# A change to a kernel

A Trainium2 kernel in raw Bass. Each change is traced through the code before it is run; then its result is given, and at the end why.

## The inputs

From the reference program:

~~~python
D_MODEL = 2048
BATCH = 1
SEQ = 256
DEPTH = 1
CHUNK = 64
Q_BLOCK = 128
MLA_HEADS = 16
QK_NOPE = 128
QK_ROPE = 64
V_HEAD = D_MODEL // MLA_HEADS
Q_LORA = 512
KV_LORA = 256
ROPE_THETA = 10000.0
CONV_CH = 1024
CONV_WIDTH = 31
MEM_LEN = 256
MEM_HEADS = 4
MEM_HEAD_DIM = D_MODEL // MEM_HEADS
D_FF = ((-(-8 * D_MODEL // 3)) + 255) // 256 * 256
N_IN = Q_LORA + KV_LORA + QK_ROPE + 2 * CONV_CH + 2 * D_MODEL
EPS = 1e-6
NEG_INF = -1e30
kernel_name = "hybrid_mla_conformer_gated_block"
_drawn_inputs = setup_inputs
def setup_inputs(seed: int = 0) -> dict:
    key = jax.random.key(seed)
    ks = jax.random.split(key, 32)
    f32 = jnp.float32
    L = DEPTH
    def w(k, shape, fan_in):
        return jax.random.normal(k, shape, f32) * (fan_in ** -0.5)
    def gain(k, shape):
        return 1.0 + 0.02 * jax.random.normal(k, shape, f32)
    def bias(k, shape):
        return 0.02 * jax.random.normal(k, shape, f32)
    x = jax.random.normal(ks[0], (BATCH, SEQ, D_MODEL), f32)
    mem = jax.random.normal(ks[1], (BATCH, MEM_LEN, D_MODEL), f32)
    offset = jax.random.randint(ks[2], (BATCH, 1), 0, 4096, dtype=jnp.int32)
    positions = (offset + jnp.arange(SEQ, dtype=jnp.int32)[None, :]).astype(jnp.int32)
    return {
        "x": x,
        "mem": mem,
        "positions": positions,
        "norm_mix": gain(ks[3], (L, D_MODEL)),
        "w_in": w(ks[4], (L, D_MODEL, N_IN), D_MODEL),
        "b_conv_in": bias(ks[5], (L, 2 * CONV_CH)),
        "norm_cq": gain(ks[6], (L, Q_LORA)),
        "w_uq": w(ks[7], (L, Q_LORA, MLA_HEADS * (QK_NOPE + QK_ROPE)), Q_LORA),
        "norm_ckv": gain(ks[8], (L, KV_LORA)),
        "w_ukv": w(ks[9], (L, KV_LORA, MLA_HEADS * (QK_NOPE + V_HEAD)), KV_LORA),
        "w_dw": w(ks[10], (L, CONV_WIDTH, CONV_CH), CONV_WIDTH),
        "b_dw": bias(ks[11], (L, CONV_CH)),
        "ln_conv_g": gain(ks[12], (L, CONV_CH)),
        "ln_conv_b": bias(ks[13], (L, CONV_CH)),
        "w_pw2": w(ks[14], (L, CONV_CH, D_MODEL), CONV_CH),
        "b_pw2": bias(ks[15], (L, D_MODEL)),
        "w_o": w(ks[16], (L, D_MODEL, D_MODEL), D_MODEL),
        "norm_cross": gain(ks[17], (L, D_MODEL)),
        "norm_mem": gain(ks[18], (L, D_MODEL)),
        "w_q_mem": w(ks[19], (L, D_MODEL, D_MODEL), D_MODEL),
        "w_kv_mem": w(ks[20], (L, D_MODEL, 2 * D_MODEL), D_MODEL),
        "w_o_mem": w(ks[21], (L, D_MODEL, D_MODEL), D_MODEL),
        "norm_ffn": gain(ks[22], (L, D_MODEL)),
        "w_gate": w(ks[23], (L, D_MODEL, D_FF), D_MODEL),
        "w_up": w(ks[24], (L, D_MODEL, D_FF), D_MODEL),
        "w_down": w(ks[25], (L, D_FF, D_MODEL), D_FF),
        "norm_final": gain(ks[26], (D_MODEL,)),
    }
def setup_inputs(seed=0):
    import zlib
    import numpy as np
    out = dict(_drawn_inputs(seed))
    spreads = {}
    factors = {'norm_mix': 6.791,
     'b_conv_in': 7.061,
     'norm_cq': 8.0,
     'norm_ckv': 8.0,
     'b_dw': 3.741,
     'ln_conv_g': 6.968,
     'ln_conv_b': 7.746,
     'b_pw2': 4.701,
     'norm_cross': 8.0,
     'norm_mem': 8.0,
     'norm_ffn': 4.021,
     'norm_final': 2.896}
    for name, (base, spread) in spreads.items():
        noise = np.random.default_rng([zlib.crc32(name.encode()), seed]).standard_normal(out[name].shape)
        drawn = base * np.exp(spread * noise) if base else spread * noise
        out[name] = __import__('jax').numpy.asarray(drawn.astype(out[name].dtype))
    for name, factor in factors.items():
        out[name] = (out[name] * factor).astype(out[name].dtype)
    return out
~~~

## The kernel

This version passes the check below. Parts that the changes do not touch are left out, as marked.

~~~python
import math
from contextlib import ExitStack
import numpy as np
import concourse.bass as bass
from concourse import mybir
F32 = mybir.dt.float32
F32R = mybir.dt.float32r
I32 = mybir.dt.int32
ACT = mybir.ActivationFunctionType
ALU = mybir.AluOpType
AX = mybir.AxisListType
ds = bass.ds
P = 128
TOK = 256
NB = TOK // P
D = 2048
DK = D // P
CH = 512
Q_LORA, KV_LORA, ROPE, NOPE, VH = 512, 256, 64, 128, 128
# ... lines 20 to 24 left out
FK = D_FF // P
EPS = 1e-6
# ... lines 27 to 31 left out
RING = 4
# ... lines 33 to 45 left out
T_G, T_H, T_I, T_J = 256, 288, 320, 496
T_END = 592
C_A, C_B, C_C, C_E, C_D, C_F, C_G, C_H, C_I, C_J = 0, 2, 6, 30, 38, 42, 46, 50, 54, 76
# ... lines 49 to 52 left out
Z_X, Z_CQ, Z_CKV, Z_F, Z_H, Z_J = 0, 8, 10, 12, 20, 28
R_X, R_CQ, R_CKV, R_MEM, R_LN, R_CROSS, R_FFN, R_FIN = range(8)
# ... lines 55 to 61 left out
def program(nc, x, memT, positions, vecs, w_in, w_uq, w_ukv, w_dwT, w_pw2, b_pw2, w_o, w_q_mem, w_kv_mem,
# ... lines 63 to 68 left out
    out_v = out.rearrange("o (b p) d -> (o p) b d", p=P)
    ctx = ExitStack()
    with ctx:
        def sb(stack, name, shape, dt=F32):
            return stack.enter_context(nc.sbuf_tensor(name, shape, dt))
        def sem(name):
            return ctx.enter_context(nc.semaphore(name))
        ident = sb(ctx, "ident", [P, P])
        ones = sb(ctx, "ones", [P, 1])
        vecT = sb(ctx, "vecT", [P, NVEC])
# ... lines 79 to 84 stand in the diff
        row_r = [sb(ctx, f"row_r{j}", [P, 4, TOK], F32R) for j in range(2)]
        key_h = row_r
        stage = sb(ctx, "stage", [P, NB, CH])
        junk = sb(ctx, "junk", [P, CH])
        inv_freq = sb(ctx, "inv_freq", [P, ROPE // 2])
        pos_i = sb(ctx, "pos_i", [P, NB], I32)
        pos_f = sb(ctx, "pos_f", [P, NB])
# ... lines 92 to 95 left out
        sq = sb(ctx, "sq", [P, 8, NB, 4])
        ssum = sb(ctx, "ssum", [P, 8, NB])
        mean_sq = sb(ctx, "mean_sq", [P, 8, NB])
        rfac = sb(ctx, "rfac", [P, 8, NB])
        half_rx = sb(ctx, "half_rx", [P, NB])
        minus_half = sb(ctx, "minus_half", [P, NB])
        table_out = sb(ctx, "table_out", [P, 1])
        negmax = sb(ctx, "negmax", [P, NB, 2])
        rowsum = sb(ctx, "rowsum", [P, NB, 2])
        rowinv = sb(ctx, "rowinv", [P, NB, 2])
# ... lines 106 to 111 stand in the diff
        mem_k = xs[:, :, :].rearrange("p b d -> p (b d)").rearrange("p (k t) -> p k t", t=TOK)
        sq_age = ExitStack()
        sqT = sb(sq_age, "sqT", [P, DK, TOK])
        sq_age.close()
        early = ExitStack()
        gates = sb(early, "gates", [P, NB, 2 * D])
        mixT = [sb(early, f"mixT{j}", [P, DK, TOK], F32R) for j in range(2)]
# ... lines 119 to 141 left out
        memV = sb(middle, "memV", [P, NB, D])
# ... lines 143 to 152 left out
        actT = [sb(late, f"actT{j}", [P, FK, TOK], F32R) for j in range(2)]
# ... lines 154 to 157 left out
        acc = ctx.enter_context(nc.psum_tensor("acc", [P, NB, CH], F32))
        tp = ctx.enter_context(nc.psum_tensor("tp", [P, 2, CH], F32))
# ... lines 160 to 165 left out
        tile_done = sem("tile_done")
        acc0_full = sem("acc0_full")
# ... lines 168 to 172 left out
        square_sum = sem("square_sum")
        ms_ready = sem("ms_ready")
        r_ready = sem("r_ready")
# ... lines 176 to 185 left out
        sums_step = sem("sums_step")
# ... lines 187 to 206 left out
            ("m_norm", "m_turned", "m_out", "m_pv", "o_hi", "o_done"))
        key_hi, key_lo, val_hi, val_lo, m_out_hi = (sem(n) for n in
            ("key_hi", "key_lo", "val_hi", "val_lo", "m_out_hi"))
        x_new, x_turned, x_gained, x_hi_out, x_lo_out = (sem(n) for n in
            ("x_new", "x_turned", "x_gained", "x_hi_out", "x_lo_out"))
        silu_done, act_turned, act_hi_out, act_lo_out = (sem(n) for n in
            ("silu_done", "act_turned", "act_hi_out", "act_lo_out"))
# ... lines 214 to 219 stand in the diff
                vecT[:, ROW[name] + k:ROW[name] + k + 1]
        def cols(start, n):
            return slice(start, start + n) if isinstance(start, int) else ds(start, n)
        flat = "p f b j -> p (f b j)"
        wdw_raw = ln_tok[:, 0, 0:CT * TAPS].rearrange("p (j w) -> p j w", w=TAPS)
        def mem_rows(g):
            return (row_r, 2 * g) if g < 2 else (mixT, 2 * g)
# ... lines 227 to 230 left out
        def _(sp):
            def tile(base, t, src, kt, n, ahead=0):
                s = t % RING
                if ahead >= 0 and not (isinstance(base, int) and base + t < RING):
                    sp.wait_ge(lo_done, base + (t + ahead - RING + 1))
                dst = raw[:, s, 0:kt * n].rearrange("p (k n) -> p k n", k=kt)
                sp.dma_start(dst, src).then_inc(raw_full[s], 16)
            def x_piece(lo, hi, done):
                sp.dma_start(xs[:, :, lo:hi], x_v[:, :, lo:hi]).then_inc(done, 16)
# ... lines 240 to 249 left out
            with sp.Fori(0, 2) as i:
                col_a = sp.snap(i * CH + COL_U)
                col_g = sp.snap(i * CH + (COL_U + CONV_CH))
# ... lines 253 to 255 left out
            with sp.Fori(0, PAIRS) as i:
                col_gate = sp.snap(i * CH + COL_G)
                col_uq = sp.snap(i * UQ)
                col_ukv = sp.snap(i * CH)
# ... lines 260 to 265 left out
            for w_v, n_chunks, n_tiles, first in ((wkv_v, 8, 8, T_E), (wpw_v, 4, 4, T_D), (wo_v, 4, 8, T_F),
                                                  (wq_v, 4, 8, T_G), (wom_v, 4, 8, T_H)):
                with sp.Fori(0, n_chunks) as i:
                    col = sp.snap(i * CH)
                    for t in range(n_tiles):
                        tile(i * n_tiles + first, t, w_v[:, 2 * t:2 * t + 2, ds(col, CH)], 2, CH)
            with sp.Fori(0, D_FF // CH) as i:
                col = sp.snap(i * CH)
                for t in range(16):
                    w_v, k = (wg_v, t) if t < 8 else (wu_v, t - 8)
                    tile(i * 16 + T_I, t, w_v[:, 2 * k:2 * k + 2, ds(col, CH)], 2, CH)
            with sp.Fori(0, 4) as i:
                col = sp.snap(i * CH)
                for t in range(24):
# ... lines 280 to 295 stand in the diff
                for b in range(NB):
                    if first and not (isinstance(chunk, int) and chunk == 0):
                        pe.wait_ge(acc_free[b], chunk)
                    for k in range(kt):
                        hi = lhs[0][:, k0 + k, b * P:(b + 1) * P]
                        lo = lhs[1][:, k0 + k, b * P:(b + 1) * P]
# ... lines 302 to 308 stand in the diff
                    if last and b == 0:
                        ins.then_inc(acc0_full, 1)
                ins.then_inc(tile_done, 1)
            def turn_group(q, bank, blocks):
                if not (isinstance(q, int) and q == 0):
                    pe.wait_ge(turned_out[bank], q)
                for j, src in enumerate(blocks):
                    ins = turn(tp[:, bank, j * P:(j + 1) * P], src, ident[:, :])
# ... lines 317 to 325 left out
            def keep_busy(n):
                for _ in range(n):
                    mm(ov[:, 0:P], ident[:, :], ident[:, :], start=True, stop=True)
            def head_products():
                def passes(a, w, k, first, end):
                    for b in range(NB):
                        ins = mm(acc[:, b, :], mixT[a][:, k, b * P:(b + 1) * P], w[:, 0, k * CH:(k + 1) * CH],
                                 start=first, stop=end)
# ... lines 334 to 336 left out
                passes(0, w_hi, 0, True, False)
                pe.wait_ge(hi_done, 1)
                passes(0, w_hi, 1, False, False)
                pe.wait_ge(turned_out[0], 1)
                passes(1, w_hi, 0, False, False)
# ... lines 342 to 345 left out
                passes(0, w_lo, 1, False, False).then_inc(tile_done, 1)
# ... lines 347 to 366 left out
            for t in range(8, 16):
                pos = t - 8
                pe.wait_ge(lo_done, t + 1)
                for b in range(NB):
                    if pos == 0:
                        pe.wait_ge(acc_free[b], 1)
                    for k in range(2):
                        n = COL_U - COL_KV
                        hi = mixT[0][:, 2 * pos + k, b * P:(b + 1) * P]
                        lo = mixT[1][:, 2 * pos + k, b * P:(b + 1) * P]
                        o = acc[:, b, 0:n]
                        whi = w_hi[:, t % RING, k * n:(k + 1) * n]
                        wlo = w_lo[:, t % RING, k * n:(k + 1) * n]
# ... lines 380 to 382 left out
                    if pos == 7 and b == 0:
                        ins.then_inc(acc0_full, 1)
                ins.then_inc(tile_done, 1)
# ... lines 386 to 456 left out
            def kv_products(base, chunk):
                pe.wait_ge(lo_done, base + 12)
                pe.wait_ge(acc_free[0], chunk)
                for h in range(2):
                    o = acc[:, 0, h * TOK:(h + 1) * TOK]
                    at = slice(h * (NOPE + VH), h * (NOPE + VH) + NOPE)
                    for k in range(2):
                        hi, lo = (ckvT[j][:, k, :] for j in range(2))
                        whi, wlo = w_hi[:, (10 + k) % RING, at], w_lo[:, (10 + k) % RING, at]
# ... lines 466 to 468 left out
                ins.then_inc(acc0_full, 1)
                pe.wait_ge(acc_free[1], chunk)
                for b in range(NB):
                    o = acc[:, 1, b * 2 * VH:(b + 1) * 2 * VH]
                    for k in range(2):
                        hi, lo = (ckvT[j][:, k, b * P:(b + 1) * P] for j in range(2))
                        whi, wlo = (w[:, (10 + k) % RING, 0:CH].rearrange("p (h d) -> p h d", h=2)[:, :, NOPE:]
# ... lines 476 to 479 left out
                        if b == 1:
                            ins.then_inc(tile_done, 1)
            def tile_products(base, t, pos, n_tiles, lhs, k0, kt, n, chunk):
                s = t % RING
                first, last = pos == 0, pos == n_tiles - 1
                pe.wait_ge(lo_done, base + (t + 1))
                for b in range(NB):
                    if first:
                        pe.wait_ge(acc_free[b], chunk)
                    for k in range(kt):
                        hi = lhs[0][:, k0 + k, b * P:(b + 1) * P]
                        lo = lhs[1][:, k0 + k, b * P:(b + 1) * P]
# ... lines 492 to 495 left out
                    if last and b == 0:
                        ins.then_inc(acc0_full, 1)
                ins.then_inc(tile_done, 1)
# ... lines 499 to 563 left out
            def mem_attention(t, h, q):
                if t == 0:
                    turn_stage(q, 2 * h + 2 * (S_G + 1))
                if t == 1:
# ... lines 568 to 571 left out
                    for b in range(NB):
                        for k in range(4):
                            o = sc[:, 0, b * TOK:(b + 1) * TOK]
                            hi, lo = (memqT[j][:, k, b * P:(b + 1) * P] for j in range(2))
# ... lines 576 to 588 left out
                if t == 4:
# ... lines 590 to 593 left out
                    for g, bank in enumerate((ov, xt)):
                        for m in range(2):
                            for kb in range(2):
                                o = bank[:, m * TOK:(m + 1) * TOK]
                                at = slice((2 * g + m) * P, (2 * g + m + 1) * P)
                                mm(o, val_h[1][:, kb, at], probs_mT[0][:, kb, :], start=kb == 0, stop=False)
                                mm(o, val_h[0][:, kb, at], probs_mT[1][:, kb, :], start=False, stop=False)
                                ins = mm(o, val_h[0][:, kb, at], probs_mT[0][:, kb, :], start=False, stop=kb == 1)
                        ins.then_inc(m_pv, 1)
            for t in range(8):
                x_operand(t, 0, Q_F)
                products(T_G, t, 8, crossT, 2 * t, 2, CH, C_G)
                if t == 1:
                    turn_stage(Q_F, 2 * (S_F + 4))
            with pe.Fori(1, 4) as c:
                for t in range(8):
                    products(c * 8 + T_G, t, 8, crossT, 2 * t, 2, CH, c + C_G)
                    for step in HEAD_PE.get(t, ()):
                        mem_attention(step, c - 1, c + (Q_G - 1))
            for t in range(8):
                if t % 2 == 0:
                    pe.wait_ge(o_done, t + 2)
                products(T_H, t, 8, oT, 2 * t, 2, CH, C_H)
# ... lines 617 to 619 left out
            for t in range(8):
                x_operand(t, 3, Q_H)
                products(T_I, t, 8, crossT, 2 * t, 2, CH, C_I)
                if t == 1:
                    turn_stage(Q_H, 2 * (S_H + 4))
            for t in range(8):
                products(T_I + 8, t, 8, crossT, 2 * t, 2, CH, C_I + 1)
            with pe.Fori(1, D_FF // CH) as i:
                for t in range(8):
                    products(i * 16 + T_I, t, 8, crossT, 2 * t, 2, CH, 2 * i + C_I)
                for t in range(8):
                    products(i * 16 + (T_I + 8), t, 8, crossT, 2 * t, 2, CH, 2 * i + (C_I + 1))
            def down(c, first, last=False):
                for t in range(20 if last else 24):
# ... lines 634 to 642 stand in the diff
                        if b == 0:
# ... lines 644 to 657 stand in the diff
                down(c, False)
            down(3, False, last=True)
            last_tiles(3 * 24 + T_J)
        @block.scalar
        def _(act):
            fn = nc.scalar.activation
            def split_hi(base, t, width=TW):
                s = t % RING
                act.wait_ge(raw_full[s], base * 4 + (16 * (t // RING) + 16))
                if not (isinstance(base, int) and base + t < RING):
                    act.wait_ge(tile_done, base + (t - RING + 1))
                fn(w_hi[:, s, 0:width], raw[:, s, 0:width], ACT.Copy).then_inc(hi_done, 1)
            def acc_full(b, chunk, last_tile):
                if b == 0:
                    act.wait_ge(acc0_full, chunk + 1)
                else:
                    act.wait_ge(tile_done, last_tile)
            def turned_hi_part(g, count, dst, gain=None, scale=1.0):
                act.wait_ge(turned, count)
                if gain is None:
                    fn(dst[0].rearrange("p k t -> p (k t)"), tp[:, g, :], ACT.Copy, scale=scale)\
                        .then_inc(turned_hi, 1)
                else:
                    for k in range(2):
                        ins = fn(dst[k], tp[:, g, k * TOK:(k + 1) * TOK], ACT.Copy, scale=gain[k])
                    ins.then_inc(turned_hi, 1)
            def sum_squares(n, norm, b, c, src, scale=None):
                if not (isinstance(n, int) and n == 0):
                    act.wait_ge(square_sum, n)
                kw = {} if scale is None else {"scale": scale}
                fn(junk[:, 0:src.shape[-1]], src, ACT.Square,
                   accum_out=sq[:, norm, b, cols(c, 1)], **kw).then_inc(square_sum, 1)
            tables = [0]
            def load_table(function):
# ... lines 692 to 694 left out
                fn(table_out[:, :], minus_half[:, 0:1], function).then_inc(table_loaded, 1)
# ... lines 696 to 706 left out
            fn(w_hi[:, 0, 0:CH], raw[:, 0, 0:CH], ACT.Copy).then_inc(hi_head, 1)
            fn(w_hi[:, 0, CH:TW], raw[:, 0, CH:TW], ACT.Copy).then_inc(hi_done, 1)
# ... lines 709 to 711 left out
            for t in range(8):
                if t < 6:
                    x_hi(t + 2, "norm_mix", t + 3)
                if t == 7:
                    act.wait_ge(r_ready, R_X + 1)
                    for b in range(NB):
                        acc_full(b, C_A, 8)
                        fn(stage[:, b, :], acc[:, b, :], ACT.Copy, scale=rfac[:, R_X, b:b + 1]).then_inc(stage_full, 1)
# ... lines 720 to 731 left out
            for t in range(8):
# ... lines 733 to 740 left out
                if t == 7:
                    act.wait_ge(turned, 2 * Q_CQ + 2)
                    for b in range(NB):
                        acc_full(b, C_A + 1, 16)
                        fn(stage[:, b, 0:COL_U - COL_KV], acc[:, b, 0:COL_U - COL_KV], ACT.Copy,
                           scale=rfac[:, R_X, b:b + 1]).then_inc(stage_full, 1)
# ... lines 747 to 759 left out
            for c in range(4):
                for t in range(8):
# ... lines 762 to 777 left out
                    if c == 0 and t == 5:
                        act.wait_ge(turned, 2 * Q_CKV + 2)
                        fn(krT[:, :], tp[:, 1, 0:TOK], ACT.Copy).then_inc(turned_out[1], 1)
# ... lines 781 to 788 left out
                    if c == 3 and t < 4:
                        if t == 0:
                            act.wait_ge(mem_in, 64)
                        for g in (2 * t, 2 * t + 1):
                            fn(sqT[:, 2 * g:2 * g + 2, :], mem_k[:, 2 * g:2 * g + 2, :], ACT.Square).then_inc(sq_done, 1)
            def attention(t, p, q):
                if t == 0:
# ... lines 796 to 798 left out
                    fn(qnT[:, :, :].rearrange("p h t -> p (h t)"), tp[:, 0, :], ACT.Copy).then_inc(turned_out[0], 1)
                if t == 1:
                    act.wait_ge(turned, 2 * q + 2)
                    fn(qrT[:, :], tp[:, 1, 0:TOK], ACT.Copy).then_inc(turned_out[1], 1)
                if t == 3:
                    act.wait_ge(max_ready, 2 * p + 2)
                    for h in range(2):
                        for b, (at, keys) in enumerate(((0, P), (P, TOK))):
                            fn(probs[:, h, at:at + keys], probs[:, h, at:at + keys], ACT.Exp,
                               bias=negmax[:, b, h:h + 1], accum_out=rowsum[:, b, h:h + 1]).then_inc(exp_done, 1)
                if t == 5:
# ... lines 810 to 812 left out
                    fn(probsT[:, :, :], sc[:, :, 0:HALF], ACT.Copy).then_inc(probs_out, 1)
            def operand_hi(g):
                dst, k0 = mem_rows(g)
# ... lines 816 to 818 left out
            def gate_and_pair(i, first, last=False):
                for t in range(12):
# ... lines 821 to 827 left out
                    if t == 9:
# ... lines 829 to 831 left out
                        for b in range(NB):
                            acc_full(b, i * 3 + (C_C + 1), i * 12 + (T_C + 10))
                            fn(q_tok[:, b, :, :].rearrange("p h d -> p (h d)"), acc[:, b, 0:UQ], ACT.Copy,
                               scale=rfac[:, R_CQ, b:b + 1]).then_inc(q_ready, 1)
                            act.wait_ge(q_ready, 2 * i + (b + 1))
                            act.sem_inc(acc_free[b], 1)
                    if t == 10:
                        if not first:
                            act.wait_ge(pv_done, i)
                        for b, dst in enumerate((knT[:, :, :].rearrange("p h t -> p (h t)"),
                                                 v_tok[:, :, :, :].rearrange("p b h d -> p (b h d)"))):
                            acc_full(b, i * 3 + (C_C + 2), i * 12 + (T_C + 12))
                            fn(dst, acc[:, b, :], ACT.Copy).then_inc(kv_ready, 1)
# ... lines 845 to 853 left out
                    if last and t == 11:
                        act.wait_ge(tile_done, i * 12 + (T_C + 8))
# ... lines 856 to 858 left out
            act.wait_ge(r_ready, R_CKV + 1)
# ... lines 860 to 863 left out
            def to_stage(chunk, last_tile, fills, before, norm):
                act.wait_ge(turned, before)
                for b in range(NB):
                    acc_full(b, chunk, last_tile)
                    fn(stage[:, b, :], acc[:, b, :], ACT.Copy, scale=rfac[:, norm, b:b + 1]).then_inc(stage_full, 1)
# ... lines 869 to 880 left out
            for t in range(8):
                if t == 7:
                    act.wait_ge(r_ready, R_MEM + 1)
# ... lines 884 to 896 left out
            for t in range(8):
# ... lines 898 to 904 left out
                if t == 5:
                    for j in range(CT):
# ... lines 907 to 909 left out
                        ins = fn(conv[:, j, :], bank[:, (j % 2) * TOK:(j % 2 + 1) * TOK], ACT.Silu,
                                 scale=vcol("ln_conv_g", j), bias=vcol("ln_conv_b", j)).then_inc(silu_ready, 1)
# ... lines 912 to 941 left out
            def x_part_hi(c, done, gain):
# ... lines 943 to 947 left out
                fn(crossT[0][:, cols(c * 4, 4), :], x_f[done % 2], ACT.Copy).then_inc(x_hi_out, 1)
# ... lines 949 to 963 left out
            def mem_attention(t, h, q):
# ... lines 965 to 969 left out
                if t == 1:
# ... lines 971 to 974 left out
                    for b in range(NB):
                        fn(probs_m[:, b, :], sc[:, 0, b * TOK:(b + 1) * TOK], ACT.Exp, scale=MEM_SCALE,
                           bias=negmax[:, b, 0:1], accum_out=rowsum[:, b, 0:1]).then_inc(m_exp, 1)
                if t == 3:
# ... lines 979 to 981 left out
                    fn(probs_mT[0][:, :, :].rearrange("p k t -> p (k t)"), sc[:, 1, :], ACT.Copy).then_inc(m_out_hi, 1)
# ... lines 983 to 987 left out
            def head_hi(t, h):
                if t == 5:
                    if not (isinstance(h, int) and h == 0):
                        act.wait_ge(m_scores, h)
                    fn(key_h[0][:, :, :], memKT[:, cols(h * 4, 4), :], ACT.Copy).then_inc(key_hi, 1)
                if t == 6:
                    if not (isinstance(h, int) and h == 0):
                        act.wait_ge(m_pv, 2 * h)
                    fn(val_h[0][:, :, :], memV[:, :, cols(h * CH, CH)], ACT.Copy).then_inc(val_hi, 1)
            for t in range(8):
                if t == 7:
                    act.wait_ge(x_new, 4)
                    act.wait_ge(r_ready, R_CROSS + 1)
# ... lines 1001 to 1020 left out
            def silu_out(chunk, last_tile, n):
                if not (isinstance(n, int) and n == 0):
                    act.wait_ge(stage_full, 2 * n + 2 * S_I)
                for b in range(NB):
                    acc_full(b, chunk, last_tile)
                    fn(silu_g[:, b, :], acc[:, b, :], ACT.Silu, scale=rfac[:, R_FFN, b:b + 1])\
# ... lines 1027 to 1029 left out
            def act_hi(n):
                act.wait_ge(act_turned, n + 1)
                fn(actT[0][:, cols(n * 4, 4), :], act_f[:, :, :], ACT.Copy).then_inc(act_hi_out, 1)
            for t in range(16):
                if t == 7:
                    act.wait_ge(r_ready, R_FFN + 1)
# ... lines 1036 to 1044 left out
                    split_hi(i * 16 + T_I, t + 4)
                    if t == 9:
                        act_hi(i - 1)
            def down(c, first, end):
                for t in range(24):
                    if t + 4 < 24 or not end:
                        split_hi(c * 24 + T_J, t + 4, down_tile((t + 4) % 24)[1] * CH)
                    if first and t == 9:
# ... lines 1053 to 1073 stand in the diff
            def split_lo(base, t, width=TW):
                s = t % RING
                dve.wait_ge(hi_done, base + (t + 1))
                V.tensor_tensor(w_lo[:, s, 0:width], raw[:, s, 0:width], w_hi[:, s, 0:width].bitcast(F32),
                                ALU.subtract).then_inc(lo_done, 1)
            def acc_full(b, chunk, last_tile):
                if b == 0:
                    dve.wait_ge(acc0_full, chunk + 1)
                else:
                    dve.wait_ge(tile_done, last_tile)
            def turned_lo_part(g, count, dst, gain=None, scale=1.0):
                dve.wait_ge(turned_hi, count)
                if gain is None:
                    V.scalar_tensor_tensor(out=dst[1][0].rearrange("p k t -> p (k t)"), in0=tp[:, g, :], scalar=scale,
                                           in1=dst[0][0].rearrange("p k t -> p (k t)").bitcast(F32),
                                           op0=ALU.mult, op1=ALU.subtract).then_inc(turned_out[g], 1)
                else:
                    for k in range(2):
                        ins = V.scalar_tensor_tensor(out=dst[1][k], in0=tp[:, g, k * TOK:(k + 1) * TOK],
                                                     scalar=gain[k], in1=dst[0][k].bitcast(F32),
                                                     op0=ALU.mult, op1=ALU.subtract)
                    ins.then_inc(turned_out[g], 1)
            sums = [0]
            def mean_square(norm, n, parts, count):
                dve.wait_ge(square_sum, count)
                if parts > 1:
                    V.tensor_reduce(ssum[:, norm, :], sq[:, norm, :, 0:parts], AX.X, ALU.add).then_inc(sums_step, 1)
                    sums[0] += 1
                    dve.wait_ge(sums_step, sums[0])
                    src = ssum[:, norm, :]
                else:
                    src = sq[:, norm, :, 0:1].rearrange("p b o -> p (b o)")
                V.tensor_scalar(mean_sq[:, norm, :], src, 1.0 / n, EPS, ALU.mult, ALU.add).then_inc(ms_ready, 1)
# ... lines 1107 to 1111 left out
            for done, ready, half in ((hi_head, lo_head, slice(0, CH)), (hi_done, lo_done, slice(CH, TW))):
                dve.wait_ge(done, 1)
                V.tensor_tensor(w_lo[:, 0, half], raw[:, 0, half], w_hi[:, 0, half].bitcast(F32),
                                ALU.subtract).then_inc(ready, 1)
# ... lines 1116 to 1118 left out
            for t in range(16):
# ... lines 1120 to 1123 left out
                if t == 4:
                    mean_square(R_X, D, 4, Z_X + 8)
                    dve.wait_ge(r_ready, R_X + 1)
                    V.tensor_scalar(half_rx[:, :], rfac[:, R_X, :], 0.5, None, ALU.mult).then_inc(half_r_ready, 1)
                if t == 8:
                    mean_square(R_CQ, Q_LORA, 1, Z_CQ + 2)
                    V.tensor_scalar(half_bg[:, :], vecT[:, ROW["b_conv_in"] + CT:ROW["b_conv_in"] + 2 * CT], 0.5,
                                    None, ALU.mult).then_inc(half_r_ready, 1)
                    dve.wait_ge(wdw_in, 16)
                    V.tensor_scalar(wdwT[:, :, 0:TAPS], wdw_raw, 0.5, None, ALU.mult).then_inc(wdw_ready, 1)
# ... lines 1134 to 1189 left out
            def attention(t, p, q):
# ... lines 1191 to 1205 left out
                if t == 7:
                    dve.wait_ge(pv_done, p + 1)
                    g = gates[:, :, cols(p * (2 * VH), 2 * VH)]
                    V.scalar_tensor_tensor(out=g, in0=g, scalar=1.0,
                                           in1=ov[:, :].rearrange("p (b n) -> p b n", b=NB),
                                           op0=ALU.add, op1=ALU.mult).then_inc(gated_step, 1)
# ... lines 1212 to 1221 left out
            def operand_lo(g):
                dst, k0 = mem_rows(g)
# ... lines 1224 to 1237 left out
            def gate_and_pair(i, first, last=False):
                for t in range(12):
# ... lines 1240 to 1262 left out
                    at = share_first if first else share_last if last else share
# ... lines 1264 to 1271 left out
            def late_taps(c, t, at=(0, 3, 6, 9, 12, 15, 18, 21, 22)):
                order = [(half, EARLY_TAPS + w) for half in range(2) for w in range(LATE)]
                for n in range(at[t], at[t + 1]):
                    half, w = order[n]
# ... lines 1276 to 1287 left out
            for t in range(8):
                split_lo(T_E + 32, t + 4)
                if t == 1:
# ... lines 1291 to 1301 left out
                    V.tensor_scalar(mean_sq[:, R_LN, :], bn2[:, :, 1], EPS, None, ALU.add).then_inc(ms_ready, 1)
                if t == 2:
                    dve.wait_ge(r_ready, R_LN + 1)
                    for b in range(NB):
                        for h in range(2):
                            V.tensor_scalar(ln_tok[:, b, h * CH:(h + 1) * CH], banks[b][h], bn2[:, b, 0:1],
                                            rfac[:, R_LN, b:b + 1], ALU.subtract, ALU.mult).then_inc(ln_ready, 1)
# ... lines 1309 to 1322 left out
            def merge(c, chunk, before):
                for b in range(NB):
                    dve.wait_ge(acc_free[b], chunk + 1)
                    V.scalar_tensor_tensor(out=stage[:, b, :], in0=gates[:, b, cols(c * CH + D, CH)], scalar=1.0,
                                           in1=stage[:, b, :], op0=ALU.add, op1=ALU.mult).then_inc(pw_step, 1)
# ... lines 1328 to 1369 left out
            def new_x(b, c, chunk, last_tile, fills, free=None, turns=None, copied=None, squared=None):
# ... lines 1371 to 1374 left out
                if copied is not None:
                    dve.wait_ge(x_new, copied)
                    dve.wait_ge(square_sum, squared)
# ... lines 1378 to 1396 left out
            def mem_attention(t, h, q):
# ... lines 1398 to 1402 left out
                if t == 1:
# ... lines 1404 to 1409 left out
                    V.tensor_scalar(negmax[:, :, 0], ssum[:, R_LN, :], MEM_SCALE, None, ALU.mult).then_inc(m_max, 1)
# ... lines 1411 to 1417 left out
                if t == 3:
                    dve.wait_ge(m_out_hi, h + 1)
                    hi, lo = (probs_mT[j][:, :, :].rearrange("p k t -> p (k t)") for j in range(2))
                    V.tensor_tensor(lo, sc[:, 1, :], hi.bitcast(F32), ALU.subtract).then_inc(m_out, 1)
                if t == 4:
                    for g, bank in enumerate((ov, xt)):
                        dve.wait_ge(o_hi, 2 * h + (g + 1))
                        hi, lo = (oT[j][:, cols(h * 4 + 2 * g, 2), :].rearrange("p k t -> p (k t)") for j in range(2))
                        V.tensor_tensor(lo, bank[:, :], hi.bitcast(F32), ALU.subtract).then_inc(o_done, 1)
# ... lines 1427 to 1464 left out
            def gated_up(b, n, chunk, last_tile):
# ... lines 1466 to 1469 left out
                V.scalar_tensor_tensor(out=stage[:, b, :], in0=acc[:, b, :], scalar=rfac[:, R_FFN, b:b + 1],
                                       in1=silu_g[:, b, :], op0=ALU.mult, op1=ALU.mult).then_inc(stage_full, 1)
                dve.wait_ge(stage_full, 2 * n + (2 * S_I + b + 1))
                dve.sem_inc(acc_free[b], 1)
            def act_turn(t, n):
# ... lines 1475 to 1483 left out
                if t == 10:
                    dve.wait_ge(act_hi_out, n + 1)
                    V.tensor_tensor(actT[1][:, cols(n * 4, 4), :], act_f[:, :, :],
                                    actT[0][:, cols(n * 4, 4), :].bitcast(F32), ALU.subtract).then_inc(act_lo_out, 1)
            for t in range(16):
                if t == 0:
                    mean_square(R_FFN, D, 4, Z_H + 8)
                if t == 14:
                    dve.wait_ge(x_new, 8)
                    dve.wait_ge(r_ready, R_FFN + 1)
# ... lines 1494 to 1504 left out
            def down(c, first, end):
                for t in range(24):
                    for b in range(NB) if t == 22 and not end else ():
                        acc_full(b, c + C_J, c * 24 + (T_J + 24))
                        V.tensor_tensor(xs[:, b, cols(c * CH, CH)], acc[:, b, :], xs[:, b, cols(c * CH, CH)],
                                        ALU.add).then_inc(x_done, 1)
                        dve.wait_ge(x_done, 2 * c + (b + 1))
                        dve.sem_inc(acc_free[b], 1)
                    if t + 4 < 24 or not end:
# ... lines 1514 to 1540 stand in the diff
            G.memset(ident[:, :], 0.0).then_inc(ident_made, 1)
            gp.wait_ge(ident_made, 1)
            G.affine_select(out=ident[:, :], in_=ident[:, :], compare_op=ALU.not_equal, fill=1.0, base=0,
                            pattern=[[-1, P]], channel_multiplier=1).then_inc(ident_made, 1)
            G.memset(minus_half[:, :], -0.5).then_inc(consts_made, 1)
            G.memset(ones[:, :], 1.0).then_inc(consts_made, 1)
            for j in range(ROPE // 2):
                ins = G.memset(inv_freq[:, j:j + 1], INV_FREQ[j])
# ... lines 1549 to 1557 left out
            for b in range(NB):
                ins = G.tensor_scalar(ang[:, b, :], inv_freq[:, :], pos_f[:, b:b + 1], None, ALU.mult)
# ... lines 1560 to 1565 left out
            for f in range(2):
                ins = G.tensor_scalar(turns[:, f, :, :], ang[:, :, :], 1.0 / two_pi, 0.25 * f, ALU.mult, ALU.add)
            step(ins)
            step(G.tensor_scalar(turns[:, :, :, :], turns[:, :, :, :], big, None, ALU.add))
            step(G.tensor_scalar(turns[:, :, :, :], turns[:, :, :, :], big, None, ALU.subtract))
            step(G.tensor_scalar(trig[:, :, :, :], turns[:, :, :, :], c1, None, ALU.mult))
# ... lines 1572 to 1580 left out
            gp.wait_ge(tile_done, 1)
# ... lines 1582 to 1588 left out
            def row_factor(norm):
                gp.wait_ge(ms_ready, norm + 1)
                G.tensor_tensor(rfac[:, norm, :], mean_sq[:, norm, :], minus_half[:, :], ALU.pow).then_inc(r_ready, 1)
            def rope(src, dst, heads, wait, before, done):
# ... lines 1593 to 1599 left out
                G.tensor_tensor(b2, src[1], tab(1), ALU.mult).then_inc(wait, 1)
# ... lines 1601 to 1606 left out
            gp.wait_ge(square_sum, Z_X + 8)
# ... lines 1608 to 1618 left out
            gp.wait_ge(r_ready, R_CKV + 1)
            for b in range(NB):
                G.tensor_scalar(stage[:, b, 0:KV_LORA], stage[:, b, 0:KV_LORA], rfac[:, R_CKV, b:b + 1], None,
                                ALU.mult).then_inc(ckv_scaled, 1)
            for c in range(1, 4):
                gp.wait_ge(tile_done, T_B + 4 * c)
# ... lines 1625 to 1640 left out
            for c in range(4):
                gp.wait_ge(tile_done, T_E + 8 * c + 8)
                gp.dma_start(xs[:, :, c * CH:(c + 1) * CH], x_v[:, :, c * CH:(c + 1) * CH]).then_inc(x_back, 16)
            row_factor(R_LN)
            gp.wait_ge(tile_done, T_D)
            gp.dma_start(row_bc[:, :], b_pw2.broadcast_to([P, D])).then_inc(row_in, 16)
            def keep_x(c, fills):
                at = gp.snap(c * CH) if not isinstance(c, int) else c * CH
                gp.wait_ge(stage_full, fills)
                G.tensor_copy(xs[:, :, cols(at, CH)], stage[:, :, :]).then_inc(x_new, 1)
            def x_part_lo(c, done):
                gp.wait_ge(x_hi_out, done + 1)
                hi, lo = (crossT[j][:, cols(c * 4, 4), :] for j in range(2))
                G.tensor_tensor(lo, x_f[done % 2], hi.bitcast(F32), ALU.subtract).then_inc(x_lo_out, 1)
# ... lines 1655 to 1661 left out
            gp.dma_start(row_bc[:, :], norm_final.rearrange("(o n) -> o n", o=1).broadcast_to([P, D]))\
                .then_inc(gain_in, 16)
            gp.wait_ge(gain_in, 16)
            for c in range(3):
                gp.wait_ge(square_sum, Z_J + 2 * c + 2)
                at = slice(c * CH, (c + 1) * CH)
                G.tensor_tensor(xs[:, :, at], xs[:, :, at], row_bc[:, None, at].broadcast_to([P, NB, CH]),
                                ALU.mult).then_inc(gained, 1)
# ... lines 1670 to 1676 stand in the diff
        "w_q_mem", "w_kv_mem", "w_o_mem", "w_gate", "w_up", "w_down", "norm_final"]
def kernel(**inputs):
    import numpy as _np
    import concourse.bacc as _bacc
    from concourse import mybir as _mybir
    from concourse.bass_utils import run_bass_kernel_spmd as _run
    nc = _bacc.Bacc("TRN2", target_bir_lowering=False, num_devices=1)
# ... lines 1684 to 1692 left out
    args.append(nc.dram_tensor("out_0_dram", (1, TOK, D), F32, kind="ExternalOutput").ap())
# ... lines 1694 to 1696 left out
~~~

## The check

Each version is built for the chip and then run in the instruction-level simulator with its race detector on. The run must end, and the outputs must be finite and agree with the reference within bounds. A version can fail by a data race, a semaphore race, a deadlock, NaN or inf, wrong values, a read of memory that it has not written, or a refusal by the build. The simulator fills memory that was never written with NaN and refuses most reads of bytes that still belong to an earlier tile.

## Change 1, to the kernel above

~~~diff
--- before.py
+++ after.py
@@ -79,6 +79,7 @@
         half_bg = sb(ctx, "half_bg", [P, CT])
         wdwT = sb(ctx, "wdwT", [P, CT, 32])
         mask = sb(ctx, "mask", [P, HALF])
+        sb(ctx, "gap_rows", [P, 96])
         row_age = ExitStack()
         row_bc = sb(row_age, "row_bc", [P, D])
         row_age.close()
@@ -106,6 +107,8 @@
         bn6 = sb(ctx, "bn6", [P, NB, 2, 6])
         bn2 = sb(ctx, "bn2", [P, NB, 2])
         xs = sb(ctx, "xs", [P, NB, D])
+        last_sums = sb(ctx, "last_sums", [P, 80])
+        sq_half, first_squares = last_sums[:, 0:1], last_sums[:, 8:8 + NB]
         raw = sb(ctx, "raw", [P, RING, TW])
         w_hi = sb(ctx, "w_hi", [P, RING, TW], F32R)
         w_lo = sb(ctx, "w_lo", [P, RING, TW], F32R)
@@ -214,6 +217,7 @@
         x_done = sem("x_done")
         table_loaded = sem("table_loaded")
         gained = sem("gained")
+        half_full, x_part, r_final = sem("half_full"), sem("x_part"), sem("r_final")
         y_left, y_right, y_out = sem("y_left"), sem("y_right"), sem("y_out")
         def vcol(name, k):
             return vecT[:, ds(k + ROW[name], 1)] if not isinstance(k, int) else \
@@ -280,16 +284,16 @@
                     k, kt = down_tile(t)
                     tile(i * 24 + T_J, t, wd_v[:, k:k + kt, ds(col, CH)], kt, CH)
             for b in range(NB):
-                for c in range(2, 4):
+                for c, ready, n in ((2, y_right, 1), (0, y_left, 1), (3, y_right, 2)):
                     at = slice(c * CH, (c + 1) * CH)
-                    sp.wait_ge(y_right, 2 * b + c - 1)
+                    sp.wait_ge(ready, 2 * b + n)
                     sp.dma_start(out_v[:, b, at], xs[:, b, at]).then_inc(y_out, 16)
-            sp.wait_ge(y_out, 96)
+            sp.wait_ge(y_out, 128)
         @block.tensor
         def _(pe):
             mm = nc.tensor.matmul
             turn = nc.tensor.transpose
-            def products(base, t, n_tiles, lhs, k0, kt, n, chunk):
+            def products(base, t, n_tiles, lhs, k0, kt, n, chunk, closed=None):
                 s = t % RING
                 first, last = t == 0, t == n_tiles - 1
                 pe.wait_ge(lo_done, base + (t + 1))
@@ -302,7 +306,7 @@
                         whi = w_hi[:, s, k * n:(k + 1) * n]
                         wlo = w_lo[:, s, k * n:(k + 1) * n]
                         o = acc[:, b, 0:n]
-                        end = last and k == kt - 1
+                        end = (last or b == closed) and k == kt - 1
                         mm(o, lo, whi, start=first and k == 0, stop=False)
                         mm(o, hi, wlo, start=False, stop=False)
                         ins = mm(o, hi, whi, start=False, stop=end)
@@ -634,9 +638,12 @@
                     k, kt = down_tile(t)
                     if first and t == 22:
                         pe.wait_ge(act_lo_out, 11)
-                    products(c * 24 + T_J, t, 24, actT, k, kt, CH, c + C_J)
+                    products(c * 24 + T_J, t, 24, actT, k, kt, CH, c + C_J,
+                             closed=1 if last and t == 19 else None)
             def last_tiles(base):
-                for b in range(NB):
+                for b, half in ((0, None), (1, 0), (1, 1)):
+                    n = CH if half is None else CH // 2
+                    o = acc[:, b, :] if half is None else tp[:, half, 0:n]
                     for t in range(20, 24):
                         s = t % RING
                         k0, kt = down_tile(t)
@@ -644,14 +651,17 @@
                             pe.wait_ge(lo_done, base + (t + 1))
                         for k in range(kt):
                             hi, lo = (actT[j][:, k0 + k, b * P:(b + 1) * P] for j in range(2))
-                            whi, wlo = w_hi[:, s, k * CH:(k + 1) * CH], w_lo[:, s, k * CH:(k + 1) * CH]
-                            mm(acc[:, b, :], lo, whi, start=False, stop=False)
-                            mm(acc[:, b, :], hi, wlo, start=False, stop=False)
-                            ins = mm(acc[:, b, :], hi, whi, start=False, stop=t == 23 and k == kt - 1)
-                        if b == 1:
+                            at = k * CH + (half or 0) * n
+                            whi, wlo = w_hi[:, s, at:at + n], w_lo[:, s, at:at + n]
+                            mm(o, lo, whi, start=b == 1 and t == 20 and k == 0, stop=False)
+                            mm(o, hi, wlo, start=False, stop=False)
+                            ins = mm(o, hi, whi, start=False, stop=t == 23 and k == kt - 1)
+                        if half == 1:
                             ins.then_inc(tile_done, 1)
                     if b == 0:
                         ins.then_inc(acc0_full, 1)
+                    elif half == 0:
+                        ins.then_inc(half_full, 1)
             pe.wait_ge(act_lo_out, 10)
             down(0, True)
             with pe.Fori(1, 3) as c:
@@ -1053,21 +1063,28 @@
                         act_hi(10)
                 for b in range(NB) if not end else ():
                     act.wait_ge(x_done, 2 * c + (b + 1))
-                    sum_squares(2 * c + (Z_J + b), R_FIN, b, c, xs[:, b, cols(c * CH, CH)])
+                    sum_squares(2 * c + (Z_J + b), R_FIN, b, c, xs[:, b, cols(c * CH, CH)], scale=D ** -0.5)
             down(0, True, False)
             with act.Fori(1, 3) as c:
                 down(c, False, False)
             down(3, False, True)
             for b in range(NB):
                 act.wait_ge(x_done, 7 + b)
-                sum_squares(6 + Z_J + b, R_FIN, b, 3, xs[:, b, 3 * CH:])
+                if b == 0:
+                    sum_squares(6 + Z_J, R_FIN, 0, 3, xs[:, 0, 3 * CH:], scale=D ** -0.5)
+                else:
+                    act.wait_ge(square_sum, 7 + Z_J)
+                    fn(junk[:, 0:CH // 2], xs[:, 1, 3 * CH:3 * CH + CH // 2], ACT.Square, scale=D ** -0.5,
+                       accum_out=sq_half[:, :]).then_inc(square_sum, 1)
+                    act.wait_ge(x_done, 9)
+                    sum_squares(8 + Z_J, R_FIN, 1, 3, xs[:, 1, 3 * CH + CH // 2:], scale=D ** -0.5)
                 act.wait_ge(gained, 3)
-                act.wait_ge(r_ready, R_FIN + 1 + b)
+                act.wait_ge(r_final, b + 1)
                 for c in range(2):
                     at = slice(c * CH, (c + 1) * CH)
                     fn(xs[:, b, at], xs[:, b, at], ACT.Copy, scale=rfac[:, R_FIN, b:b + 1]).then_inc(y_left, 1)
                 act.wait_ge(y_left, 2 * b + 2)
-                act.dma_start(out_v[:, b, 0:2 * CH], xs[:, b, 0:2 * CH]).then_inc(y_out, 16)
+                act.dma_start(out_v[:, b, CH:2 * CH], xs[:, b, CH:2 * CH]).then_inc(y_out, 16)
         @block.vector
         def _(dve):
             V = nc.vector
@@ -1514,27 +1531,49 @@
                         split_lo(c * 24 + T_J, t + 4, down_tile((t + 4) % 24)[1] * CH)
                     if first:
                         act_turn(t, 10)
+                    if end and t == 8:
+                        dve.wait_ge(square_sum, Z_J + 6)
+                        V.tensor_reduce(ssum[:, R_FIN, :], sq[:, R_FIN, :, 0:3], AX.X, ALU.add).then_inc(sums_step, 1)
+                        sums[0] += 1
+                        dve.wait_ge(sums_step, sums[0])
+                        V.tensor_scalar(first_squares[:, :], ssum[:, R_FIN, :], EPS, None, ALU.add)\
+                            .then_inc(sums_step, 1)
+                        sums[0] += 1
             down(0, True, False)
             with dve.Fori(1, 3) as c:
                 down(c, False, False)
             down(3, False, True)
             dve.wait_ge(gain_in, 16)
-            for b in range(NB):
-                acc_full(b, C_J + 3, T_END)
-                V.tensor_tensor(xs[:, b, 3 * CH:], acc[:, b, :], xs[:, b, 3 * CH:], ALU.add).then_inc(x_done, 1)
-                dve.wait_ge(x_done, 7 + b)
-                dve.wait_ge(square_sum, Z_J + 7 + b)
-                V.tensor_reduce(ssum[:, R_FIN, b:b + 1], sq[:, R_FIN, b, :], AX.X, ALU.add).then_inc(sums_step, 1)
-                sums[0] += 1
-                dve.wait_ge(sums_step, sums[0])
-                V.tensor_scalar(mean_sq[:, R_FIN, b:b + 1], ssum[:, R_FIN, b:b + 1], 1.0 / D, EPS, ALU.mult, ALU.add)\
+            def last_rows(b, at, new):
+                V.tensor_tensor(xs[:, b, at], new, xs[:, b, at], ALU.add).then_inc(x_done, 1)
+            def normalised(b, squares):
+                dve.wait_ge(square_sum, Z_J + squares)
+                V.tensor_tensor(mean_sq[:, R_FIN, b:b + 1], sq[:, R_FIN, b, 3:4], first_squares[:, b:b + 1], ALU.add)\
                     .then_inc(ms_ready, 1)
                 dve.wait_ge(gained, 3)
-                dve.wait_ge(r_ready, R_FIN + 1 + b)
+                dve.wait_ge(r_final, 1 + b)
                 V.tensor_scalar(xs[:, b, 2 * CH:3 * CH], xs[:, b, 2 * CH:3 * CH], rfac[:, R_FIN, b:b + 1], None,
                                 ALU.mult).then_inc(y_right, 1)
                 V.scalar_tensor_tensor(out=xs[:, b, 3 * CH:], in0=xs[:, b, 3 * CH:], scalar=rfac[:, R_FIN, b:b + 1],
                                        in1=row_bc[:, 3 * CH:], op0=ALU.mult, op1=ALU.mult).then_inc(y_right, 1)
+            dve.wait_ge(tile_done, T_END - 4)
+            V.tensor_tensor(xs[:, 1, 3 * CH:], acc[:, 1, :], xs[:, 1, 3 * CH:], ALU.add).then_inc(x_part, 1)
+            dve.wait_ge(acc0_full, C_J + 4)
+            last_rows(0, slice(3 * CH, 4 * CH), acc[:, 0, :])
+            dve.wait_ge(x_done, 7)
+            dve.wait_ge(sums_step, sums[0])
+            normalised(0, 7)
+            dve.wait_ge(x_part, 1)
+            dve.wait_ge(half_full, 1)
+            last_rows(1, slice(3 * CH, 3 * CH + CH // 2), tp[:, 0, 0:CH // 2])
+            dve.wait_ge(square_sum, Z_J + 8)
+            V.tensor_tensor(first_squares[:, 1:2], first_squares[:, 1:2], sq_half[:, :], ALU.add).then_inc(sums_step, 1)
+            sums[0] += 1
+            dve.wait_ge(tile_done, T_END)
+            last_rows(1, slice(3 * CH + CH // 2, 4 * CH), tp[:, 1, 0:CH // 2])
+            dve.wait_ge(x_done, 9)
+            dve.wait_ge(sums_step, sums[0])
+            normalised(1, 9)
         @block.gpsimd
         def _(gp):
             G = nc.gpsimd
@@ -1670,7 +1709,7 @@
             for b in range(NB):
                 gp.wait_ge(ms_ready, R_FIN + 1 + b)
                 G.tensor_tensor(rfac[:, R_FIN, b:b + 1], mean_sq[:, R_FIN, b:b + 1], minus_half[:, b:b + 1], ALU.pow)\
-                    .then_inc(r_ready, 1)
+                    .then_inc(r_final, 1)
 INV_FREQ = [float(f) for f in
             np.float32(1) / np.float32(10000) ** (np.arange(0, ROPE, 2, dtype=np.float32) / np.float32(ROPE))]
 _INS = ["x", "memT", "positions", "vecs", "w_in", "w_uq", "w_ukv", "w_dwT", "w_pw2", "b_pw2", "w_o",
~~~

### Trace

1. The hunks in order.
- `gap_rows` [P,96]: 384 B per partition, before `row_age`; never accessed.
- `last_sums` [P,80]: 320 B, after `xs`. `sq_half` is column 0 and `first_squares` is columns 8:10.
- Semaphores `half_full`, `x_part`, `r_final` are added.
- SP: output DMAs run in chunk order 2, 0, 3; the final `y_out` wait goes from 96 to 128.
- `products` gains `closed`, which alters only `stop`.
- `down(3)` passes `closed=1` at t=19.
- `last_tiles`: block 1 now goes to `tp` banks 0 and 1, 256 columns each.
- ACT: final squares scaled by `D ** -0.5`; block 1's last chunk squared in two halves; waits on `r_final`; its DMA covers CH:2CH.
- DVE: partial sum of squares at t=8 of `down(3)`; new tail.
- Pool: `r_ready` becomes `r_final` for the last norm.

2. Allocation. `gap_rows` precedes both `row_bc` and the `row_r` pair. After `row_age.close()`, the two 4096 B `row_r` tensors still cover the 8192 B of `row_bc` from the same start. `xs` is 16384 B and `mem_k` stays a view of it. `last_sums` is opened in `ctx`, before `sq_age`, so no later age reuses it. Growth is 704 B; several allocations are left out, so no total can be formed. The same holds for the semaphore count.

3. PE tile counts. For c=3 the base is 72+496=568. `down` runs t=0..19, and the `tile_done` increment of t=19 brings 588 = `T_END - 4`. Tiles 20..23 increment only under `if half == 1:`, giving 589..592. Can the ring starve? `split_hi` for t=23 waits for `base + (t - RING + 1)` = 588, reached before `last_tiles`. The `lo_done` wait for tiles 20..23 is in the b=0 pass, so both halves of b=1 follow it in the queue. Closed.

4. Accumulation groups. At t=19, `end = (last or b == closed) and k == kt - 1` closes `acc[:, 1, :]`. Block 0 stays open and continues with `start=False` in its own 2 KiB bank. For b=1, `start` is true at t=20, k=0 once per half. Half 0 uses `tp[:, 0, 0:256]` and half 1 uses `tp[:, 1, 0:256]`. The Trainium skill's PSUM page says a first matmul clears bits over its whole bank; the halves lie in different banks, so neither clears the other. Weight columns are k*512 + half*256, width 256, so the two halves cover each 512-wide slice exactly. The sum is tiles 0..19 from `acc` plus tiles 20..23 from `tp`.

5. Is `tp` still being read when PE reuses it? Its last known users are the turns of `turn_stage(Q_H, 2 * (S_H + 4))`, at t=1 of the first `T_I` tiles, and their readers. PE waits for `act_lo_out` 11 at t=22 of c=0. That increment follows `dve.wait_ge(act_hi_out, n + 1)`, and ACT's part follows `act_wait` on `act_turned`, that is, `act.wait_ge(act_turned, n + 1)`. The lines filling `act_f` are left out, but the value `act_turned` announces depends on them. No printed line shows a later reader of `tp`.

6. PSUM reads against writes. DVE reads `acc[:, 1, :]` after `tile_done` 588; later PE writes touch `acc[:, 0]` and `tp`. DVE reads `acc[:, 0, :]` after `acc0_full` 80, which is incremented on the last block-0 matmul. It reads `tp[:, 0]` after `half_full` 1, while PE writes the other `tp` bank. It reads `tp[:, 1]` after 592. No bank is shared at any of these times.

7. `xs[:, 1, 3*CH:]` is updated in place by the `x_part` instruction. The DVE page of the Trainium skill warns that its drain does not make a same-engine read-after-write safe. `dve.wait_ge(x_part, 1)` stands before `last_rows(1, ...)`, so both halves read the finished values. Each instruction has one PSUM tensor input and one SBUF input, which is legal.

8. `x_done` counts: six after c=0..2, then 7 for block 0, 8 for the first half, 9 for the second. ACT waits for 7, 8 and 9 in that order. DVE's last `last_rows`, which writes 1792:2048 of block 1, stands behind `dve.wait_ge(square_sum, Z_J + 8)`, so it follows ACT's squares of columns 1536:1792.

9. `square_sum`, with Z_J=28: six increments give 34. Block 0 waits for 34 and gives 35; the half waits for 35 and gives 36; `sum_squares(8 + Z_J, ...)` waits for 36 and gives 37. Each use of `junk` follows a completed one. DVE's waits are 35, 36 and 37, matching the values it reads: `sq[:, 7, 0, 3]`, `sq_half`, `sq[:, 7, 1, 3]`.

10. The DVE block at t=8 of `down(3)`. Its wait for 34 needs ACT's squares of c=2, which need `x_done` 6, issued by DVE at t=22 of c=2. ACT emits those squares before entering `down(3)`, so nothing waits in a circle. The branch is under `end`, hence outside the Fori, and `sums[0]` counts two real increments. `ssum` is awaited before the `tensor_scalar`. `sq[:, 7, :, 0:3]` gives [P,2,3] reduced to [P,2], all written by the three chunks; column 3 is written later, so it does not overlap.

11. Values. Scaling by D^-0.5 before squaring gives sum/D, so 1/D is dropped consistently on every R_FIN square. `first_squares` is the three-chunk sum plus EPS. Block 0 adds column 3. Block 1 adds `sq_half` and then column 3. EPS enters once. Reads of `first_squares` follow `dve.wait_ge(sums_step, sums[0])`, once before `normalised(0, 7)`, which also orders the later update of column 1, and again before `normalised(1, 9)`.

12. The factor chain. Seven earlier norms bring `ms_ready` to 7; `normalised` gives 8 and 9. Pool waits for `R_FIN + 1 + b` = 8, 9 and gives `r_final` 1, 2. ACT and DVE wait for `b + 1`. `gained` 3 needs only `square_sum` 34. Could a cycle arise at block 1? DVE waits for 36, which needs ACT past block 0, which needs `r_final` 1, already caused by DVE's `normalised(0, 7)`. It closes.

13. Final overwrites. `normalised(b)` rewrites `xs[:, b, 3*CH:]` only after ACT's squares complete at 35 or 37, and after `x_done` 7 or 9. `rfac` column b is written by Pool before `r_final` b+1. `row_bc` was awaited by `dve.wait_ge(gain_in, 16)`.

14. Output. `y_left` reaches 1, 2, 3, 4 in ACT's order; SP's `2 * b + 1` means chunk 0 of block b. `y_right` 2b+1 is chunk 2 and 2b+2 is chunk 3. ACT sends chunk 1 after 2b+2. All four chunks go out once per block. Eight DMAs of 16 give 128, and only the full total is awaited.

15. Weighing. No counted wait mismatches and no read lacks its producer. The riskiest new access is the reuse of `tp` for block 1's last four tiles; `pe.wait_ge(act_lo_out, 11)` orders it after the earlier readers of `tp`, and `half_full` and `tile_done` 592 order its reads. What remains open is the 704 B and the three semaphores against totals that are not printed. The forecast is a pass.

Verdict before the run: it passes the check (chance of passing: 88 in 100).

### Result

The version passed the check. It also gave the right result on a Trainium2 chip.

## Why change 1 passed

A near version failed with a data race:

~~~text
PsumBankConflict: PSUM bank conflict (core 0): DVE READ(acc) and the earlier PE WRITE(acc) both use PSUM bank 1, partitions 0-31, and nothing orders them: the earlier instruction is PE instruction #7645 and engine DVE is only synchronized with PE instructions through #7635.
Prior Instruction I-5404 :  PE Matmult out=[dt.float32@acc_set+768:[[1024, 128], [1, 256]]] in=[dt.float32r@w_hi_set+1792:[[4096, 128], [1, 256]], dt.float32r@actT1_set+10112:[[11264, 128], [1, 128]]] start_tensor_calc=False stop_tensor_calc=False tile_size=(128, 128) tile_position=(0, 0) 
[cut]
~~~

From that version to this one (the hunks that bear on the fault; 2 others are left out):

~~~diff
--- before.py
+++ after.py
@@ -307,5 +307,5 @@
                         wlo = w_lo[:, s, k * n:(k + 1) * n]
                         o = acc[:, b, 0:n]
-                        end = last and k == kt - 1
+                        end = (last or b == closed) and k == kt - 1
                         mm(o, lo, whi, start=first and k == 0, stop=False)
                         mm(o, hi, wlo, start=False, stop=False)
@@ -639,7 +639,10 @@
                     if first and t == 22:
                         pe.wait_ge(act_lo_out, 11)
-                    products(c * 24 + T_J, t, 24, actT, k, kt, CH, c + C_J)
+                    products(c * 24 + T_J, t, 24, actT, k, kt, CH, c + C_J,
+                             closed=1 if last and t == 19 else None)
             def last_tiles(base):
-                for b, at in ((0, slice(0, CH)), (1, slice(0, CH // 2)), (1, slice(CH // 2, CH))):
+                for b, half in ((0, None), (1, 0), (1, 1)):
+                    n = CH if half is None else CH // 2
+                    o = acc[:, b, :] if half is None else tp[:, half, 0:n]
                     for t in range(20, 24):
                         s = t % RING
@@ -649,14 +652,14 @@
                         for k in range(kt):
                             hi, lo = (actT[j][:, k0 + k, b * P:(b + 1) * P] for j in range(2))
-                            whi, wlo = (w[:, s, k * CH:(k + 1) * CH][:, at] for w in (w_hi, w_lo))
-                            mm(acc[:, b, at], lo, whi, start=False, stop=False, skip_group_check=b == 1)
-                            mm(acc[:, b, at], hi, wlo, start=False, stop=False, skip_group_check=b == 1)
-                            ins = mm(acc[:, b, at], hi, whi, start=False, stop=t == 23 and k == kt - 1,
-                                     skip_group_check=b == 1)
-                        if at.stop == CH and b == 1:
+                            at = k * CH + (half or 0) * n
+                            whi, wlo = w_hi[:, s, at:at + n], w_lo[:, s, at:at + n]
+                            mm(o, lo, whi, start=b == 1 and t == 20 and k == 0, stop=False)
+                            mm(o, hi, wlo, start=False, stop=False)
+                            ins = mm(o, hi, whi, start=False, stop=t == 23 and k == kt - 1)
+                        if half == 1:
                             ins.then_inc(tile_done, 1)
                     if b == 0:
                         ins.then_inc(acc0_full, 1)
-                    elif at.start == 0:
+                    elif half == 0:
                         ins.then_inc(half_full, 1)
             pe.wait_ge(act_lo_out, 10)
@@ -1542,7 +1545,6 @@
             down(3, False, True)
             dve.wait_ge(gain_in, 16)
-            def last_rows(b, at):
-                V.tensor_tensor(xs[:, b, at], acc[:, b, at.start - 3 * CH:at.stop - 3 * CH], xs[:, b, at], ALU.add)\
-                    .then_inc(x_done, 1)
+            def last_rows(b, at, new):
+                V.tensor_tensor(xs[:, b, at], new, xs[:, b, at], ALU.add).then_inc(x_done, 1)
             def normalised(b, squares):
                 dve.wait_ge(square_sum, Z_J + squares)
@@ -1555,16 +1557,19 @@
                 V.scalar_tensor_tensor(out=xs[:, b, 3 * CH:], in0=xs[:, b, 3 * CH:], scalar=rfac[:, R_FIN, b:b + 1],
                                        in1=row_bc[:, 3 * CH:], op0=ALU.mult, op1=ALU.mult).then_inc(y_right, 1)
+            dve.wait_ge(tile_done, T_END - 4)
+            V.tensor_tensor(xs[:, 1, 3 * CH:], acc[:, 1, :], xs[:, 1, 3 * CH:], ALU.add).then_inc(x_part, 1)
             dve.wait_ge(acc0_full, C_J + 4)
-            last_rows(0, slice(3 * CH, 4 * CH))
+            last_rows(0, slice(3 * CH, 4 * CH), acc[:, 0, :])
             dve.wait_ge(x_done, 7)
             dve.wait_ge(sums_step, sums[0])
             normalised(0, 7)
+            dve.wait_ge(x_part, 1)
             dve.wait_ge(half_full, 1)
-            last_rows(1, slice(3 * CH, 3 * CH + CH // 2))
+            last_rows(1, slice(3 * CH, 3 * CH + CH // 2), tp[:, 0, 0:CH // 2])
             dve.wait_ge(square_sum, Z_J + 8)
             V.tensor_tensor(first_squares[:, 1:2], first_squares[:, 1:2], sq_half[:, :], ALU.add).then_inc(sums_step, 1)
             sums[0] += 1
             dve.wait_ge(tile_done, T_END)
-            last_rows(1, slice(3 * CH + CH // 2, 4 * CH))
+            last_rows(1, slice(3 * CH + CH // 2, 4 * CH), tp[:, 1, 0:CH // 2])
             dve.wait_ge(x_done, 9)
             dve.wait_ge(sums_step, sums[0])
~~~

It could most easily have broken where DVE reads block 1's first half while PE is still multiplying the second half. `o = acc[:, b, :] if half is None else tp[:, half, 0:n]` sends the halves to different `tp` banks. `acc[:, 1, :]` is read only after `dve.wait_ge(tile_done, T_END - 4)`, past its last write.

The near version kept both halves in `acc[:, 1, :]`. Its message names a PE write at `acc_set+768`, which is 512 + 256: the second half, in bank 1. The weight offset 1792 is slot 1 (1024) plus 512 + 256, so tile 21 with k=1. The DVE read is likely the first half's `last_rows`, released by `half_full`. With two k-steps in tile 20, the write is the tenth matmul after the first half, matching #7645 against #7635. The columns differ but the bank is the same.

The rule is in the message and the PSUM page of the Trainium skill: two engines on one bank and quadrant need an order, whatever the address. The page reports collisions with wrong data on trn2. The near version on a chip: not run.

`x_part` orders the two in-place adds on `xs`.

The trace in hindsight. The forecast was right. Step 6 decided it, by checking PSUM by bank at each DVE read; step 4 adds that the two `start` flags fall in different banks. Step 15 ranked the reuse of `tp` as riskiest, whereas the near run broke in `acc` bank 1.

Step 12 is false at "`gained` 3 needs only `square_sum` 34": Pool also waits `gp.wait_ge(gain_in, 16)` first. Step 5 writes "`act_wait` on `act_turned`", a name the code does not have, and corrects it in the same sentence to `act.wait_ge(act_turned, n + 1)`.

Steps 2 and 5 rested on left-out lines. The pass settles that the 704 B and three semaphores fit, and that the checker found no unordered `tp` user. The other counts recompute: 588, 592, 80, 34 to 37, 128.

To carry over. When a PSUM result is split so that one engine can read the first part while PE computes the rest, check that the parts lie in different banks, since disjoint columns of one bank still conflict. Check also that every partial sum left behind is read only after its own last matmul.
